# A change to a kernel

A Trainium2 kernel in raw Bass. Each change is traced through the code before it is run; then its result is given, and at the end why.

## The inputs

From the reference program:

~~~python
D_MODEL = 1024
BATCH = 1
SEQ = 512
DEPTH = 2
D_MIX = D_MODEL
W_CONV = D_MIX // 4
W_GLA = D_MIX // 4
W_MLA = D_MIX // 4
W_CFM = D_MIX // 4
SC_WIDTH = 3
GLA_HEADS = 4
GLA_DV = W_GLA // GLA_HEADS
GLA_DK = GLA_DV // 2
GLA_LOWRANK = 16
GLA_TAU = 16.0
GLA_CHUNK = 64
MLA_HEADS = 4
MLA_V_DIM = W_MLA // MLA_HEADS
MLA_NOPE = 64
MLA_ROPE = 32
MLA_Q_RANK = 256
MLA_KV_RANK = 128
ROPE_BASE = 10000.0
Q_BLOCK = 128
CFM_WIDTH = 31
D_FF = 2816
FFN_CONV_WIDTH = 3
DN_ALPHA = (2.0 * DEPTH) ** 0.25
DN_BETA = (8.0 * DEPTH) ** -0.25
EPS = 1e-5
SPLIT_SIZES = (
    W_CONV, W_CONV, W_CONV,
    GLA_HEADS * GLA_DK, GLA_HEADS * GLA_DK, W_GLA, W_GLA,
    GLA_LOWRANK, GLA_LOWRANK,
    MLA_Q_RANK, MLA_KV_RANK, MLA_ROPE,
    2 * W_CFM,
)
D_IN = sum(SPLIT_SIZES)
DEPTH_2 = 1
CTX_LEN = 256
GRID_W = 64
MIX_W = 2 * D_MODEL
SSD_HEADDIM = 64
SSD_W = 3 * MIX_W // 4
SSD_HEADS = SSD_W // SSD_HEADDIM
SSD_GROUPS = 4
SSD_HPG = SSD_HEADS // SSD_GROUPS
SSD_STATE = 128
def setup_inputs(seed=0):
    out = dict(first_inputs(seed))
    for name, value in second_inputs(seed + 1).items():
        if name != "x":
            out[name + "_2"] = value
    return out
def setup_inputs(seed=0):
    import zlib
    import numpy as np
    out = dict(_drawn_inputs(seed))
    spreads = {}
    factors = {'b_gla_a': 8.0,
     'g_gla_head': 6.704,
     'g_mla_q': 6.305,
     'g_mla_kv': 4.272,
     'g_cfm_ln': 5.17,
     'b_cfm_ln': 4.92,
     'g_branch': 3.417,
     'ctx_2': 7.158,
     'c_ctx_2': 8.0,
     'b_mod_2': 2.88,
     'norm1_w_2': 5.312,
     'norm2_w_2': 3.384,
     'conv_b_2': 21.996,
     'd_skip_2': 35.232,
     'ssd_norm_w_2': 6.205,
     'pool_scale_2': 2.799,
     'router_b_2': 6.975,
     'b1_2': 24.877,
     'b2_2': 64.0,
     'final_norm_w_2': 8.148}
    for name, (base, spread) in spreads.items():
        noise = np.random.default_rng([zlib.crc32(name.encode()), seed]).standard_normal(out[name].shape)
        drawn = base * np.exp(spread * noise) if base else spread * noise
        out[name] = jnp.asarray(drawn.astype(out[name].dtype))
    for name, factor in factors.items():
        out[name] = (out[name] * factor).astype(out[name].dtype)
    return out
~~~

## The kernel

This version passes the check below. Parts that the changes do not touch are left out, as marked.

~~~python
from contextlib import ExitStack
import numpy as np
import concourse.bass as bass
from concourse import mybir
P = 128
T = 512
TB = T // P
D = 1024
KD = D // P
DEPTH = 2
D_FF = 2816
KF = D_FF // P
# ... lines 13 to 35 left out
SSD_W = SSD_HEADS * HEAD_W
GW = HPG * HEAD_W
XC = SSD_W // P
SSD_TAPS = 5
DT_W = 2 * SSD_HEADS
EXPERTS = 32
TOP_K = 4
SPLITS = 6
MOE_TILES = 3 * KD
NSPLIT = 3
ACT_SLOTS = 9
ROWS_X = 2 * T
NO_LOGIT = -3e38
# ... lines 49 to 55 stand in the diff
EPS2 = 1e-6
RING = 8
TILE = 1024
TWO_PI = 2.0 * np.pi
WORK = 26016
ROUNDER = float(1.5 * 2 ** 23)
F32 = mybir.dt.float32
F32R = mybir.dt.float32r
# ... lines 64 to 74 left out
CONST_COLS = [("ident", P), ("ones", P), ("ones_d", P), ("ones_mix", P), ("heads64", P), ("upto", P), ("after", P),
# ... lines 76 to 100 left out
    def up(self, *names):
        self.n += 1
        for name in names:
            self.note(*name)
        return 1
# ... lines 106 to 109 left out
def build(nc, io, marks, found):
    with ExitStack() as ctx:
        def sb(name, shape, dt=F32):
            return ctx.enter_context(nc.sbuf_tensor("sb_" + name, shape, dt))
        def sem(name):
            return ctx.enter_context(nc.semaphore(name))
        pe_done, act_done, dve_done = sem("pe_done"), sem("act_done"), sem("dve_done")
        moe_pe_done, moe_act_done, moe_dve_done = sem("moe_pe_done"), sem("moe_act_done"), sem("moe_dve_done")
        moe_pool_done = sem("moe_pool_done")
        pool_done = sem("pool_done")
        s_iota = sem("iota_loaded")
        s_bias = sem("expert_biases_loaded")
# ... lines 122 to 128 left out
        s_freed = sem("weight_parts_used")
        sems = {"pe": pe_done, "act": act_done, "dve": dve_done, "pool": pool_done}
# ... lines 131 to 139 left out
        bank_pairs = [ctx.enter_context(nc.psum_tensor(f"bank{i}", [P, 1024], F32)) for i in range(4)]
        banks = [bank_pairs[i // 2][:, i % 2 * 512:(i % 2 + 1) * 512] for i in range(8)]
        x_rows = nc.dram_tensor("x_rows", (ROWS_X, D), F32, kind="Internal").ap()
        y_rows = nc.dram_tensor("y_rows", (ROWS_X, D), F32, kind="Internal").ap()
# ... lines 144 to 151 left out
        rows_sb = sb("rows", [P, NROWS])
# ... lines 153 to 164 left out
        def const(name):
            a, n = CONST_AT[name]
            return consts[:, a:a + n]
# ... lines 168 to 177 left out
        def region(n):
            place[0] += n
            assert place[0] <= WORK, place
            return work[:, place[0] - n:place[0]]
        def rows(n, t=T):
            return region(n * t).rearrange("p (c t) -> p c t", t=t)
# ... lines 184 to 189 left out
        kc = rows(HEADS)
        qc = rows(HEADS)
        vmla = rows(TB, MIX)
        score = rows(2)
        probs = rows(2)
        pos_i = probs[:, 0, :].bitcast(I32)
        probs_t = region(2 * TB * T).rearrange("p (r s t) -> p r s t", s=TB, t=T)
        negmax, rsum = region(16), region(16)
        turned_at = place[0]
        turned = rows(2)
        place[0] = turned_at
        qdiag = region(2 * HEADS * T).rearrange("p (d j n) -> p d j n", d=2, j=TB)
# ... lines 202 to 204 left out
        dtmp = rows(2)
        khat = region(4 * P).rearrange("p (d r s) -> p d r s", d=2, r=2)
        qhat = region(4 * T).rearrange("p (d r t) -> p d r t", d=2, r=2)
# ... lines 208 to 216 left out
        ubuf = rows(4, T + 2)
        cbuf = rows(4)
        gbuf = rows(2)
# ... lines 220 to 225 left out
        mod_rows = rows(2)
        place[0] = 0
        xtok = rows(TB, SSD_W)
        btok = rows(TB, GROUPS * P)
        y_start = place[0]
        xctx = rows(CB, SSD_W)
        bctx = rows(CB, GROUPS * P)
        place[0] = y_start
        ytok = rows(TB, SSD_W)
        states = rows(2, SSD_W)
        xw_at = place[0]
        xw, xs = region(SSD_W), region(SSD_W)
        seg_at = place[0]
        seg_in = rows(2, HPG * P)
        seg = rows(2, HPG * P)
        cbm = rows(1, GROUPS * P)[:, 0, :]
        dt_raw, dt, la, cs, ecs, etot = (rows(NB, DT_W) for _ in range(6))
# ... lines 243 to 245 left out
        probe = sb("probe", [P, 1])
# ... lines 247 to 276 left out
        act_hi, act_lo = parts("act_hi", KD, P), parts("act_lo", KD, P)
# ... lines 278 to 280 left out
        picks_e = parts("picks_e", TB, 4)
        w_parts = [nc.alloc_sbuf_tensor_at(f"w_part{i}", [P, TILE], F32R, offset=x_at + 4 * i * TILE)[:] for i in range(8)]
        w_parts += [parts(f"w_part{8 + i}", 1, TILE)[:, 0, :] for i in range(2 * SPLITS - 8)]
        w_hi, w_lo = w_parts[0::2], w_parts[1::2]
        biases = parts("biases", 1, 3 * D)[:, 0, :]
        h2 = rows(TB, D)
        pick_first = act_lo[:, 0:TB, :]
        picks_e_first = act_lo[:, TB, 0:4 * TB].rearrange("p (b c) -> p b c", c=4)
# ... lines 289 to 295 stand in the diff
        slots = region(P)
        rank_e = region(TB)
        meta = region(4)
        gate_next, gate_cur = region(1), region(1)
        row_next, passed = region(1), region(4)
        idx_next, idx_cur = region(1).bitcast(I32), region(1).bitcast(I32)
        last_rows = turn_tables[:, 0, :]
        slot_row = region(TB)
        token_row = region(TB)
        iota = region(T)
        logits = rows(TB, EXPERTS + TOP_K)
        marked = rows(TB, EXPERTS + TOP_K)
        top8, sought = rows(TB, 8), rows(TB, 8)
        chosen, gate, rank = rows(TB, EXPERTS), rows(TB, EXPERTS), rows(TB, EXPERTS)
        gate_sum = region(TB)
        n_blk, blk_end, above = region(EXPERTS), region(EXPERTS), region(EXPERTS)
        of_block = region(EXPERTS)
        tab = region(2)
        logits_t = u_part[:, 0, :]
        table_f = rows(4, MAX_BLOCKS + 1)
        table = rows(4, MAX_BLOCKS + 1).bitcast(I32)
# ... lines 317 to 319 left out
        def when(*name):
            return marks[name][1] if marks is not None else 1
        def reached(*name):
            return (sems[marks[name][0]], marks[name][1]) if marks is not None else (pe_done, 1)
        def in_turn(i, *name, more=True, back=0):
            key, count = marks[("moe" if more or back else "moe_last",) + name] if marks is not None else ("pe", 1)
            return i * per_turn(key) + (per_turn(key) * (1 - back) + count)
        def own_turn(i, did):
            return i * per_turn(did.key) + (per_turn(did.key) + did.n)
# ... lines 329 to 335 left out
        def _(sp):
# ... lines 337 to 342 left out
            sp.dma_start(rows_sb[:], io["rows"].to_broadcast([P, NROWS])).then_inc(s_pos, 16)
            n_tiles = io["wstream"].shape[0]
            for n in range(n_tiles):
# ... lines 346 to 348 left out
                if n == RING + 1:
                    sp.wait_ge(dve_done, when("zeros"))
                    zeros = padc[:].rearrange("p a t -> p (a t)")[:, 0:D]
                    sp.dma_start(x_rows[T:, :].rearrange("(g p) d -> p g d", p=P),
                                 zeros.unsqueeze(1).to_broadcast([P, ROWS_X // P - TB, D])).then_inc(s_zero, 16)
# ... lines 354 to 366 left out
            for t in range(RING, MOE_TILES):
# ... lines 368 to 370 left out
            with sp.Fori(0, last) as i:
                e = sp.value_load(table[0:1, 0, bass.ds(i + 1, 1)], min_val=0, max_val=EXPERTS - 1)
                for t in range(MOE_TILES):
                    load(e, t, s_lo, i * MOE_TILES + (MOE_TILES + t + 1 - RING))
# ... lines 375 to 381 left out
        def _(pool):
            pool.wait_ge(pe_done, when("full", "proj", 0, "cq1"))
            pool.dma_start(y_rows.rearrange("(g p) d -> p g d", p=P),
                           padc[:].rearrange("p a t -> p (a t)")[:, 0:D].unsqueeze(1).to_broadcast(
                               [P, ROWS_X // P, D])).then_inc(s_put, 16)
            did = Count("pool", found)
            for l in range(DEPTH):
                pool.wait_ge(dve_done, when("query", l, HEADS - 1))
                nc.gpsimd.memset(qdiag, 0.0).then_inc(pool_done, did.up(("qdiag_zero", l)))
            pool.wait_ge(pe_done, when("full", "up", DEPTH - 1, KF - 1, 1))
            pool.dma_start(hc, io["ctx"].rearrange("p (k t) -> p k t", t=CTX)).then_inc(s_ctx, 16)
            pool.wait_ge(act_done, when("norm_out", ("ln2", DEPTH - 1), KD - 1))
            pool.dma_start(residual.rearrange("p (k t) -> p k t", t=T), hT[:]).then_inc(s_res, 16)
            pool.wait_ge(s_res, 16)
            pool.wait_ge(dve_done, when("gated", Z_BESIDE - 1))
            pool.dma_start(hT[:], residual.rearrange("p (k t) -> p k t", t=T)).then_inc(s_res, 16)
            pool.wait_ge(pe_done, when("full", "yt", MIXED_ORDER[-1]))
            pool.dma_start(iota, io["iota"]).then_inc(s_iota, 16)
# ... lines 400 to 405 stand in the diff
                           allow_small_or_imprecise_dtypes=True).then_inc(pool_done, did.up(("token_row",)))
            pool.wait_ge(pool_done, did.n)
            for i in range(P // EXPERTS):
                r = slice(i * EXPERTS, (i + 1) * EXPERTS)
                nc.gpsimd.tensor_copy(idents[r, :], const("ident")[r, r]).then_inc(pool_done, did.up(("idents",)))
            pool.wait_ge(pool_done, did.n)
            pool.wait_ge(pe_done, when("full", "out2", KD - 1))
            nc.gpsimd.tensor_copy(sel, idents[:, 0:1].to_broadcast([P, P])).then_inc(pool_done,
# ... lines 414 to 433 left out
            pick_slots(did, pool_done, j, e)
            pool.wait_ge(pool_done, did.n)
            for b in range(TB):
                nc.gpsimd.tensor_scalar(pick[:, b, :], slots, rank_e[:, b:b + 1], None,
                    ALU.is_equal).then_inc(pool_done, did.up(("second_pick",)))
            pool.wait_ge(act_done, when("first_meta_kept"))
            nc.gpsimd.tensor_tensor(row_next, meta[:, 0:1], slot_row[:, 0:1], ALU.add).then_inc(pool_done, did.up())
            nc.gpsimd.tensor_tensor(gate_next, meta[:, 1:2], meta[:, 2:3], ALU.add).then_inc(pool_done, did.up())
            pool.wait_ge(pool_done, did.n)
            nc.gpsimd.tensor_copy(idx_next, row_next).then_inc(pool_done, did.up(("first_route",)))
            pool.wait_ge(pool_done, did.n)
# ... lines 445 to 447 left out
            def route(i, more):
                turn_did = Count("pool", found, ("moe" if more else "moe_last",))
                after(turn_did, 0, (moe_pool_done, own_turn(i, turn_did)), (s_put, i * 16 + 16))
                nc.gpsimd.tensor_copy(gate_cur, gate_next).then_inc(moe_pool_done, turn_did.up(("gate_cur",)))
                nc.gpsimd.tensor_copy(idx_cur, idx_next).then_inc(moe_pool_done, turn_did.up())
                if more:
                    e, j = block_of(i, 1)
                    e_then, j_then = block_of(i, 2)
                    pool.wait_ge(moe_pool_done, own_turn(i, turn_did))
                    pool.wait_ge(moe_act_done, in_turn(i, "meta_kept", more=more))
                    nc.gpsimd.tensor_tensor(row_next, meta[:, 0:1], slot_row[:, bass.ds(j, 1)],
                        ALU.add).then_inc(moe_pool_done, turn_did.up())
                    pool.wait_ge(moe_pool_done, own_turn(i, turn_did))
# ... lines 461 to 463 left out
                    after(turn_did, 2, (moe_pool_done, own_turn(i, turn_did)), (moe_pe_done, in_turn(i, "x_t", 1, back=1)))
                    gather()
                    pick_slots(turn_did, moe_pool_done, j_then, e_then)
                    after(turn_did, 1, (moe_pool_done, own_turn(i, turn_did)))
# ... lines 468 to 470 left out
                    pool.wait_ge(moe_pe_done, in_turn(i, "y_bias", more=more))
                    nc.gpsimd.tensor_copy(sel, idents[:, bass.ds(e, 1)].to_broadcast([P, P])).then_inc(
                        moe_pool_done, turn_did.up(("sel",)))
                    after(turn_did, 3, (moe_pool_done, own_turn(i, turn_did)), (moe_act_done, in_turn(i, "y_kept", 1,
                        more=more)))
# ... lines 476 to 483 left out
        def _(pe):
# ... lines 485 to 588 left out
            ident, ones, ones_mix, ones_d = const("ident"), const("ones"), const("ones_mix"), const("ones_d")
# ... lines 590 to 758 left out
                def up(t, c, v):
                    hi, lo = split_tile(t)
                    pe.wait_ge(dve_done, when("w_lo", l, t))
                    out = bank("up", l, c, v)
                    for k in range(KD):
                        three(out, hi, lo, h_hi, h_lo, k, k, k == 0, k == KD - 1,
                              *(("up", l, c, v) if k == KD - 1 else ()))
                    did.note("split_used", l, t)
                    used()
# ... lines 768 to 1110 left out
        def _(act):
            did = Count("act", found)
            norms = []
            def deviation(tag, eps="eps", width=T, scale=1.0, out=None):
# ... lines 1115 to 1122 left out
                nc.scalar.activation(out, bank_of("var", tag)[:, 0:width], ACT.Sqrt, bias=const(eps),
                    scale=scale).then_inc(act_done, did.up(("free", "var", tag), ("deviation", tag)))
# ... lines 1125 to 1147 left out
            for l in range(DEPTH):
# ... lines 1149 to 1171 left out
                for b in range(TB):
                    act.wait_ge(pe_done, when("full", "mv", l, b))
                    act.wait_ge(act_done, did.n)
                    nc.scalar.activation(vmla[:, b, :], bank_of("mv", l, b)[:, 0:MIX], ACT.Copy).then_inc(act_done,
                        did.up(("free", "mv", l, b), ("mv_kept", l, b)))
                def turned_out(i):
# ... lines 1178 to 1180 left out
                    nc.scalar.activation(probs_t[:, h % 2, :, b * P:(b + 1) * P], bank_of("turn", l,
                        i)[:].rearrange("p (s t) -> p s t", t=P), ACT.Copy).then_inc(act_done, did.up(("free",
                        "turn", l, i), ("turned", l, i)))
                def keep_latent(pair):
                    act.wait_ge(pe_done, when("full", "yc", l, pair))
                    act.wait_ge(act_done, did.n)
                    nc.scalar.activation(y[:, 4 + pair, :], bank_of("yc", l, pair)[:],
                        ACT.Copy).then_inc(act_done, did.up(("free", "yc", l, pair), ("yc", l, pair)))
                def keep_values(first):
                    for b in range(first, first + 2):
                        act.wait_ge(pe_done, when("full", "gv", l, b))
                        act.wait_ge(act_done, did.n)
                        nc.scalar.activation(vtok[:, b, :], bank_of("gv", l, b)[:, 0:MIX],
                            ACT.Copy).then_inc(act_done, did.up(("free", "gv", l, b), ("gv_kept", l, b)))
                keep("q", scale=DK ** -0.5)
                for i in range(HEADS * TB):
# ... lines 1197 to 1209 left out
                    if i == DECAY_STEP + 1:
                        for d in range(2):
                            act.wait_ge(dve_done, when("la_abs", l, d))
                            nc.scalar.activation(e_la[:, d, :], e_la[:, d, :], ACT.Exp, scale=-1.0).then_inc(act_done,
# ... lines 1214 to 1225 left out
                for j in range(TB):
                    for d in range(2):
                        act.wait_ge(dve_done, when("kdec_arg", l, j, d))
                        nc.scalar.activation(kdec[:, d], kdec[:, d], ACT.Exp, scale=-1.0).then_inc(act_done,
                            did.up(("kdec_exp", l, j, d)))
                    for d in range(2):
                        if 0 < (TB - 1 - j, j)[d]:
# ... lines 1233 to 1237 left out
                            nc.scalar.activation(khat[:, d, j % 2, :], cpos[:, d, j * P:(j + 1) * P], ACT.Exp,
                                bias=cpos[:, d, a:a + 1], scale=-1.0).then_inc(act_done, did.up())
# ... lines 1240 to 1247 left out
                    for h in range(HEADS):
                        act.wait_ge(pe_done, when("full", "goff", l, j, h))
                        src = bank_of("goff", l, j, h)
                        if j > 0:
                            act.wait_ge(act_done, did.n)
                            nc.scalar.activation(amat(h)[:, j, 0:j * P], src[:, 0:j * P],
                                ACT.Copy).then_inc(act_done, did.up(*([("free", "goff", l, j,
                                h)] if j == TB - 1 else [])))
                        if j < TB - 1:
                            act.wait_ge(act_done, did.n)
                            nc.scalar.activation(amat(h)[:, j, (j + 1) * P:T], src[:, (j + 1) * P:T],
                                ACT.Copy).then_inc(act_done, did.up(("free", "goff", l, j, h)))
# ... lines 1260 to 1262 left out
                nc.scalar.activation(proj[:, SLOT["gg0"], :], proj[:, SLOT["gg0"], :], ACT.Silu).then_inc(act_done,
# ... lines 1264 to 1271 left out
                for c in range(2):
                    act.wait_ge(pe_done, when("full", "yb", l, c))
                    act.wait_ge(act_done, did.n)
                    nc.scalar.activation(proj[:, SLOT["b0"] + c, :], bank_of("yb", l, c)[:],
                        ACT.Copy).then_inc(act_done, did.up(("free", "yb", l, c)))
# ... lines 1277 to 1288 left out
                def round_tile_ff(t):
# ... lines 1290 to 1292 left out
                    nc.scalar.activation(split_hi[t % NSPLIT], ring[:, n % RING, :], ACT.Copy).then_inc(act_done,
# ... lines 1294 to 1301 left out
                def gated(c):
# ... lines 1303 to 1306 left out
                    nc.scalar.activation(gbuf[:, c % 2, :], cbuf[:, 2 * c % 4, :], ACT.Silu).then_inc(act_done,
                        did.up(("silu_ff", l, c)))
                act.wait_ge(dve_done, when("pads_ff", l))
                def round_act_ff(c):
                    act.wait_ge(dve_done, when("prod_ff", l, c))
                    nc.scalar.activation(act_hi_ff[:, c % ACT_SLOTS, :], gbuf[:, c % 2, :], ACT.Copy).then_inc(act_done,
                        did.up(("act_hi_ff", l, c)))
                def keep_mod_rows(c):
# ... lines 1315 to 1317 left out
                    nc.scalar.activation(mod_rows[:, c % 2, :], bank_of("mod_rows", c)[:], ACT.Copy).then_inc(act_done,
                        did.up(("mod_rows_kept", c), ("free", "mod_rows", c)))
                for t, (kind, c, v) in enumerate(FFN_SEQ):
# ... lines 1321 to 1342 left out
                    nc.scalar.activation(ubuf[:, i % 4, 1:T + 1], bank_of("up", l, c, v)[:],
                        ACT.Copy).then_inc(act_done, did.up(("free", "up", l, c, v), ("up_kept", l, c, v)))
# ... lines 1345 to 1362 left out
            for part, at, width in (("x", 0, T), ("c", T, CTX)):
                act.wait_ge(pe_done, when("full", "dt_of", part))
                act.wait_ge(act_done, did.n)
                nc.scalar.activation(dt_t[:, at:at + width], bank_of("dt_of", part)[:, 0:width],
                    ACT.Copy).then_inc(act_done, did.up(("free", "dt_of", part), ("dt_kept",)))
            def convolved_x(c):
# ... lines 1369 to 1371 left out
                nc.scalar.activation(dst, conv_x[:, c % 2], ACT.Silu, bias=col2("conv_b", c)).then_inc(act_done,
# ... lines 1373 to 1378 left out
            def to_tokens(c):
                for kind, n, xd, bd in (("x", TB, xtok, btok), ("c", CB, xctx, bctx)):
# ... lines 1381 to 1383 left out
                    nc.scalar.activation(dst[:, :, o:o + P], bank_of("tok", kind, c)[:,
                        0:n * P].rearrange("p (b m) -> p b m", m=P), ACT.Copy).then_inc(act_done, did.up(("free",
                        "tok", kind, c), ("tokens", kind, c)))
            act.wait_ge(dve_done, when("pads2"))
            def keep_channels(kind, pad, width, c):
# ... lines 1389 to 1392 left out
                nc.scalar.activation(pad[:, c % 2, 2:width + 2], bank_of("chan", kind, c)[:, 0:width],
                    ACT.Copy).then_inc(act_done, did.up(("free", "chan", kind, c), ("chan_kept", kind, c)))
# ... lines 1395 to 1405 left out
            nc.scalar.activation(dt[:], dt[:], ACT.Exp, scale=-1.0).then_inc(act_done, did.up())
            act.wait_ge(act_done, did.n)
            nc.scalar.activation(dt[:], dt[:], ACT.Ln, bias=const("ones")[:, 0:1]).then_inc(act_done,
# ... lines 1409 to 1411 left out
            def pool_out(g):
# ... lines 1413 to 1415 left out
                nc.scalar.activation(pool_raw[g], bank_of("pool", g)[:], ACT.Copy).then_inc(act_done,
# ... lines 1417 to 1424 left out
            nc.scalar.activation(flat(cs), bank_of("cs")[:, 0:NB * DT_W], ACT.Copy).then_inc(act_done,
# ... lines 1426 to 1434 left out
            for s, (d, kind, b) in enumerate(SCAN):
                if s in POOL_BEFORE:
                    pool_out(POOL_BEFORE[s])
                if kind == "x":
# ... lines 1439 to 1442 left out
                    nc.scalar.activation(hT[:, i, :], bank_of("z", *divmod(i, TB))[:], ACT.Copy).then_inc(act_done,
# ... lines 1444 to 1455 left out
            for i in range(Z_BESIDE):
                act.wait_ge(act_done, did.n)
                nc.scalar.activation(hT[:, i, :], hT[:, i, :], ACT.Silu).then_inc(act_done, did.up(("z_silu", i)))
            act.wait_ge(dve_done, when("pool_pads"))
            for g in range(4):
# ... lines 1461 to 1463 left out
                nc.scalar.activation(pool_in[:, g % 2, :, POOL_PAD:POOL_PAD + GRID_W], pool_raw[g].rearrange("p (r t) -> p r t", t=GRID_W), ACT.Copy).then_inc(act_done, did.up(("pool_kept", g)))
# ... lines 1465 to 1469 left out
            for i in range(Z_BESIDE, SSD_W // 512 * TB):
# ... lines 1471 to 1473 left out
                nc.scalar.activation(zs[:, i % 2, :], bank_of("z", *divmod(i, TB))[:], ACT.Silu).then_inc(act_done,
# ... lines 1475 to 1479 left out
            nc.scalar.activation(rs_tok[:], sumsq[:], ACT.Sqrt, bias=const("eps2"),
                scale=1.0 / SSD_W).then_inc(act_done, did.up(("tok_dev",)))
            def round_out2(n):
# ... lines 1483 to 1489 left out
                nc.scalar.activation(out2_hi[n % 3].rearrange("p (j m) -> p j m", m=P),
                    ring[:, r:r + 4, k % 8 * P:(k % 8 + 1) * P], ACT.Copy).then_inc(act_done, did.up(("out2_hi", n)))
            def round_mixed(i):
                k = MIXED_ORDER[i]
                name, scale = (("poolw", k - XC), col2("pool_scale", k - XC)) if k >= XC else (("yt", k),
                    col2("ssd_norm_w", k))
                act.wait_ge(pe_done, when("full", *name))
                nc.scalar.activation(mixed_hi[k], bank_of(*name)[:], ACT.Copy, scale=scale).then_inc(act_done,
# ... lines 1498 to 1502 left out
            for g in range(4):
                act.wait_ge(pe_done, when("full", "z", *divmod(SSD_W // 512 * TB - 1, TB)))
                round_mixed(g)
                if g < 3:
                    round_out2(g)
            for n in range(2 * MIXED):
                if 4 <= n + TURN_AHEAD < MIXED:
                    round_mixed(n + TURN_AHEAD)
# ... lines 1511 to 1517 stand in the diff
                if n in (MIXED + 3, MIXED + 5, MIXED + 7, MIXED + 9):
                    square_out((n - MIXED - 3) // 2)
            for k in range(4, KD):
                square_out(k)
            deviation(("x2",), "eps2")
            shifted(("x2",), xT, xT, KD, lambda k: modv[:, 3 * KD + k, 0:1])
            for b in range(TB):
                if b == TB // 2:
# ... lines 1526 to 1528 left out
                for half in range(2):
                    act.wait_ge(pe_done, when("full", "h2t", b, half))
                    act.wait_ge(act_done, did.n)
                    nc.scalar.activation(h2[:, b, half * 512:(half + 1) * 512], bank_of("h2t", b, half),
                        ACT.Copy).then_inc(act_done, did.up(("h2_row", b, half), ("free", "h2t", b, half)))
            n_tiles = io["wstream"].shape[0]
            by_slot = lambda b: banks[b].rearrange("p (k s) -> p k s", s=P)
            def round_tile(i, t):
                act.wait_ge(s_tile[t % RING], i * (16 * MOE_TILES // RING) + 16 * (n_tiles // RING + t // RING + 1))
                if t >= SPLITS:
                    act.wait_ge(s_freed, i * MOE_TILES + (t + 1 - SPLITS))
                nc.scalar.activation(w_hi[t % SPLITS], ring[:, t % RING, :], ACT.Copy).then_inc(s_hi, 1)
            act.wait_ge(pe_done, when("full", "h2t", TB - 1, 1))
            act.wait_ge(dve_done, when("normed_all", ("x2",)))
            for t in range(SPLITS):
                act.wait_ge(s_tile[t % RING], 16 * (n_tiles // RING + t // RING + 1))
                nc.scalar.activation(w_hi[t % SPLITS], ring[:, t % RING, :], ACT.Copy).then_inc(s_hi, 1)
            for half in range(2):
                act.wait_ge(pe_done, when("first_x_t", half))
                nc.scalar.activation(xg_hi[:, 4 * half:4 * half + 4, :], by_slot((6, 0)[half]),
                    ACT.Copy).then_inc(act_done, did.up(("first_xg_hi", half)))
            act.wait_ge(pe_done, when("first_meta"))
            nc.scalar.activation(meta, banks[7][:, 0:4], ACT.Copy).then_inc(act_done, did.up(("first_meta_kept",)))
            act.wait_ge(dve_done, when("table"))
# ... lines 1553 to 1572 stand in the diff
                        turn_did.up(("meta_kept",)))
                for t in range(KD + SPLITS - 1, KD + SPLITS + 2):
                    round_tile(i, t)
# ... lines 1576 to 1582 stand in the diff
                if more:
                    for half in range(2):
                        act.wait_ge(moe_pe_done, in_turn(i, "x_t", half, more=more))
                        nc.scalar.activation(xg_hi[:, 4 * half:4 * half + 4, :], by_slot((6, 0)[half]),
                            ACT.Copy).then_inc(moe_act_done, turn_did.up(("xg_hi", half)))
                    for t in range(MOE_TILES, MOE_TILES + SPLITS):
                        round_tile(i, t)
                act.wait_ge(s_freed, i * MOE_TILES + MOE_TILES)
                act.wait_ge(moe_pool_done, in_turn(i, "gate_cur", more=more))
                act.wait_ge(s_put, i * 16 + 16)
                for n in range(2):
                    nc.scalar.activation(y_slot[:, n * 512:(n + 1) * 512], banks[4 + n], ACT.Copy,
                        scale=gate_cur).then_inc(moe_act_done, turn_did.up(("y_kept", n)))
                if more:
# ... lines 1597 to 1607 left out
        def _(dve):
# ... lines 1609 to 1626 left out
            def centre(tag, src, n):
# ... lines 1628 to 1630 left out
                for k in range(n):
                    nc.vector.tensor_tensor(src[:, k, :], src[:, k, :], mean[:], ALU.subtract).then_inc(dve_done,
# ... lines 1633 to 1669 left out
            nc.vector.tensor_scalar(ang, ang, const("inv_freq")[both, :], None, ALU.mult).then_inc(dve_done, did.up())
            dve.wait_ge(dve_done, did.n)
            for out, shift in ((sin_t, 0.0), (cos_t, 0.25)):
# ... lines 1673 to 1681 left out
                nc.vector.tensor_scalar(turns, turns, ROUNDER, None, ALU.subtract).then_inc(dve_done, did.up())
# ... lines 1683 to 1702 left out
            for l in range(DEPTH):
# ... lines 1704 to 1749 left out
                def decay(piece):
# ... lines 1751 to 1755 left out
                    if piece == 2:
                        for d in range(2):
                            dve.wait_ge(act_done, when("la_log", l, d))
                            nc.vector.scalar_tensor_tensor(out=z_la[:, d, :], in0=z_la[:, d, :], scalar=0.0,
                                in1=e_la[:, d, :], op0=ALU.min, op1=ALU.subtract).then_inc(dve_done, did.up())
# ... lines 1761 to 1771 left out
                    if piece in (6, 7):
# ... lines 1773 to 1777 left out
                        nc.vector.tensor_tensor(z_la[:, d, :].rearrange("p (n s) -> p n s", s=SUB), pos, anchor,
                            ALU.subtract).then_inc(dve_done, did.up(("qdiag_arg", l, d)))
                    if 9 <= piece < 13:
                        h = piece - 9
                        dve.wait_ge(pool_done, when("qdiag_zero", l))
# ... lines 1783 to 1819 left out
                def key_args(j):
                    for d in range(2):
# ... lines 1822 to 1828 left out
                        nc.vector.tensor_tensor(kdec[:, d], pos.unsqueeze(1).to_broadcast([P, NSUB, P]),
                            anchor.to_broadcast([P, NSUB, P]), ALU.subtract).then_inc(dve_done,
# ... lines 1831 to 1912 left out
                def rest_of_tile_ff(t):
                    n = when("split", l, t)
                    dve.wait_ge(act_done, when("w_hi", l, t))
                    nc.vector.tensor_tensor(split_lo[t % NSPLIT], ring[:, n % RING, :], split_hi[t % NSPLIT].bitcast(F32),
                        ALU.subtract).then_inc(dve_done, did.up(("w_lo", l, t)))
# ... lines 1918 to 2040 left out
            nc.vector.tensor_tensor(flat(wdec), bank_of("total")[:, 0:NB * DT_W], flat(cs),
                ALU.subtract).then_inc(dve_done, did.up(("wdec_arg",)))
# ... lines 2043 to 2153 left out
            def pool_window(g):
# ... lines 2155 to 2175 left out
                nc.vector.tensor_tensor(pooled[:, g, :].rearrange("p (r t) -> p r t", t=GRID_W), pool_s[:,
                    1 - cur, :, inner], u[:, :, inner], ALU.subtract).then_inc(dve_done, did.up(("pooled", g)))
# ... lines 2178 to 2184 left out
            def rest_of_out2(n):
# ... lines 2186 to 2189 left out
                nc.vector.tensor_tensor(out2_lo[n % 3].rearrange("p (j m) -> p j m", m=P),
                    ring[:, r:r + 4, k % 8 * P:(k % 8 + 1) * P],
                    out2_hi[n % 3].bitcast(F32).rearrange("p (j m) -> p j m", m=P), ALU.subtract).then_inc(dve_done,
                    did.up(("out2_lo", n)))
            def rest_of_mixed(i):
                k = MIXED_ORDER[i]
                name, scale = (("poolw", k - XC), col2("pool_scale", k - XC)) if k >= XC else (("yt", k),
                    col2("ssd_norm_w", k))
                dve.wait_ge(act_done, when("mixed_hi", k))
                nc.vector.scalar_tensor_tensor(out=mixed_lo[k], in0=bank_of(*name)[:], scalar=scale,
                    in1=mixed_hi[k].bitcast(F32), op0=ALU.mult, op1=ALU.subtract).then_inc(dve_done,
# ... lines 2201 to 2216 left out
            for n in range(1, 2 * MIXED):
# ... lines 2218 to 2226 left out
                if n == MIXED + 10:
                    dve.wait_ge(act_done, when("biases_hi"))
                    nc.vector.tensor_tensor(biases[32:64, :], biases_raw[32:64, :], biases[32:64, :].bitcast(F32),
                        ALU.subtract).then_inc(dve_done, did.up(("biases",)))
# ... lines 2231 to 2247 left out
            for b in range(TB):
# ... lines 2249 to 2253 left out
                nc.vector.tensor_scalar(gate[:, b, :], logits[:, b, 0:EXPERTS], top8[:, b, 0:1], None,
                    ALU.subtract).then_inc(dve_done, did.up(("logits_less_max",)))
# ... lines 2256 to 2293 left out
            one = const("ones")[:, 0:1]
            dve.wait_ge(pool_done, when("token_row"))
            nc.vector.tensor_tensor_scan(blk_end, one.to_broadcast([P, EXPERTS]), n_blk, float(T), ALU.mult,
# ... lines 2297 to 2307 left out
            nc.vector.tensor_tensor(tab[:, 1:2], slot_row[:, 0:1], tab[:, 1:2], ALU.subtract).then_inc(dve_done, did.up())
            nc.vector.tensor_scalar(tab[:, 0:1], tab[:, 0:1], EXPERTS - 1.0, None, ALU.min).then_inc(dve_done, did.up())
            dve.wait_ge(dve_done, did.n)
            nc.vector.tensor_scalar(tab[:, 1:2], tab[:, 1:2], -float(T), TB - 1.0, ALU.add, ALU.min).then_inc(dve_done,
# ... lines 2312 to 2315 left out
            dve.wait_ge(pool_done, when("token_row"))
# ... lines 2317 to 2322 left out
            nc.vector.tensor_tensor(picks[:, :, :, 2], gate, picks[:, :, :, 1].bitcast(F32), ALU.subtract).then_inc(
# ... lines 2324 to 2330 left out
            for primed, key in ((moe_pe_done, "pe"), (moe_act_done, "act"), (moe_dve_done, "dve"),
# ... lines 2332 to 2336 left out
            by_slot = lambda b: banks[b].rearrange("p (k s) -> p k s", s=P)
            def rest_of_tile(i, t):
                dve.wait_ge(s_hi, i * MOE_TILES + (t + 1))
                nc.vector.tensor_tensor(w_lo[t % SPLITS], ring[:, t % RING, :], w_hi[t % SPLITS].bitcast(F32),
                                        ALU.subtract).then_inc(s_lo, 1)
            def rest_of_first_tile(t):
                dve.wait_ge(s_hi, t + 1)
                nc.vector.tensor_tensor(w_lo[t % SPLITS], ring[:, t % RING, :], w_hi[t % SPLITS].bitcast(F32),
                                        ALU.subtract).then_inc(s_lo, 1)
            for t in range(SPLITS // 2):
                rest_of_first_tile(t)
            for half in range(2):
                c = slice(4 * half, 4 * half + 4)
                dve.wait_ge(act_done, when("first_xg_hi", half))
                nc.vector.tensor_tensor(xg_lo[:, c, :], by_slot((6, 0)[half]), xg_hi[:, c, :].bitcast(F32),
                    ALU.subtract).then_inc(dve_done, did.up(("first_xg_kept",)))
            for t in range(SPLITS // 2, SPLITS):
                rest_of_first_tile(t)
            def expert_block(i, more):
                turn_did = Count("dve", found, ("moe" if more else "moe_last",))
# ... lines 2357 to 2378 stand in the diff
                for t in range(KD + SPLITS - 1, KD + SPLITS + 2):
                    rest_of_tile(i, t)
                rest_of_act(0)
                for t in range(KD + SPLITS + 2, 2 * KD + SPLITS - 1):
                    rest_of_tile(i, t)
                swiglu(1)
                for t in range(2 * KD + SPLITS - 1, 2 * KD + SPLITS + 1):
                    rest_of_tile(i, t)
                rest_of_act(1)
                rest_of_tile(i, 2 * KD + SPLITS + 1)
                if more:
                    for half in range(2):
                        c = slice(4 * half, 4 * half + 4)
                        dve.wait_ge(moe_act_done, in_turn(i, "xg_hi", half, more=more))
                        nc.vector.tensor_tensor(xg_lo[:, c, :], by_slot((6, 0)[half]), xg_hi[:, c, :].bitcast(F32),
                            ALU.subtract).then_inc(moe_dve_done, turn_did.up(("xg_kept", half)))
                    for t in range(MOE_TILES, MOE_TILES + SPLITS):
                        rest_of_tile(i, t)
                    dve.wait_ge(moe_dve_done, own_turn(i, turn_did))
# ... lines 2398 to 2402 left out
            dve.wait_ge(moe_pool_done, in_turn(last, "gate_cur", more=False))
# ... lines 2404 to 2424 left out
MOD_CHUNKS = 6 * D // T
# ... lines 2426 to 2442 left out
def _parts():
    out, left = [], TWO_PI
    for bits in (10, 11, 24):
        e = np.floor(np.log2(left))
        unit = 2.0 ** (e + 1 - bits)
        part = np.floor(left / unit) * unit if bits < 24 else float(np.float32(left))
        out.append(float(part))
# ... lines 2450 to 2454 left out
def _cols(a):
    return np.ascontiguousarray(a.reshape(-1, P).T)
# ... lines 2457 to 2459 left out
def _tiles(w):
    k, m = w.shape[0] // P, w.shape[1] // P
    full = -(-k // 8) * 8
    out = np.zeros((m, full // 8, P, 8, P), w.dtype)
# ... lines 2464 to 2467 left out
def layer_tiles(inp, l):
    w = inp["w_in"][l]
    zeros = lambda n: np.zeros((D, n), w.dtype)
# ... lines 2471 to 2476 left out
    cut["misc"] = np.concatenate([cut["ga"], zeros(32), kr, kr[:, 16:], kr[:, :16]], 1)
# ... lines 2478 to 2485 left out
    up = np.zeros((P, 512), w.dtype)
# ... lines 2487 to 2509 left out
    return np.concatenate([out[n].astype(f) for n, _ in CONST_COLS], 1)
# ... lines 2511 to 2518 left out
def layout(inputs):
# ... lines 2520 to 2530 left out
    rows = [inp["dt_bias_2"], inp["a_log_2"], inp["d_skip_2"], inp["router_b_2"]]
# ... lines 2532 to 2534 left out
    return {"x": np.ascontiguousarray(inp["x"][0].T.reshape(KD, P, T).transpose(1, 0, 2).reshape(P, KD * T)),
            "positions": inp["positions"], "cols": np.concatenate(cols, 1), "consts": constants(),
            "wstream": np.concatenate(tiles, 0), "iota": np.tile(np.arange(T, dtype=np.float32), (P, 1)),
# ... lines 2538 to 2557 left out
~~~

## The check

Each version is built for the chip and then run in the instruction-level simulator with its race detector on. The run must end, and the outputs must be finite and agree with the reference within bounds. A version can fail by a data race, a semaphore race, a deadlock, NaN or inf, wrong values, a read of memory that it has not written, or a refusal by the build. The simulator fills memory that was never written with NaN and refuses most reads of bytes that still belong to an earlier tile. The race detector takes semaphore waits and drains, with what follows from them, as order. Queue order serves between TensorE's matmuls and transposes, except in the row-tile case below; on another engine it does not order a compute instruction's write after an earlier compute instruction's read, whatever the distance. It also counts as data races, when nothing orders them, two engines on one PSUM bank and 32-partition quadrant, reads included; two matmuls from different row tiles of one tiling mode into one bank and quadrant; and two Pool instructions in which different Q7 cores both read or both write the same 16 partitions, the cores being counted from each operand's start partition. A wait on an engine's compute instruction covers its earlier compute instructions. Most reads of SBUF or PSUM bytes last written under another tensor's name are refused, padding included.

## Change 1, to the kernel above

~~~diff
--- before.py
+++ after.py
@@ -49,7 +49,7 @@
 PICKED = 3e38
 SWIGLU_ALPHA = 1.702
 SWIGLU_LIMIT = 7.0
-SIGMOID_LIMIT = float(1.0 / (1.0 + np.exp(-SWIGLU_ALPHA * SWIGLU_LIMIT)))
+SILU_LIMIT = float(SWIGLU_ALPHA * SWIGLU_LIMIT / (1.0 + np.exp(-SWIGLU_ALPHA * SWIGLU_LIMIT)))
 MAX_BLOCKS = T * TOP_K // P + EXPERTS
 ALPHA = (2.0 * DEPTH) ** 0.25
 EPS = 1e-5
@@ -289,7 +289,7 @@
         raw_at = place[0]
         block_rows = region(D)
         y_slot = region(D)
-        g_part, sig = region(D // 2), region(D // 2)
+        silu = rows(2, D // 2)
         u_part = rows(2, D // 2)
         biases_raw = work[:, raw_at:raw_at + 3 * D]
         idents = region(EXPERTS)
@@ -400,6 +400,9 @@
             for half in range(2):
                 for at, name, n in ((0, "b1", 2 * D), (2 * D, "b2", D)):
                     pool.dma_start(biases_raw[half * 32:half * 32 + 32, at:at + n], io[name]).then_inc(s_bias, 16)
+            up_bias = biases_raw[0:64, 0:2 * D].rearrange("p (n two) -> p n two", two=2)[:, :, 1:2]
+            pool.wait_ge(s_bias, 64)
+            nc.gpsimd.tensor_scalar(up_bias, up_bias, 1.0, None, ALU.add).then_inc(pool_done, did.up(("bias_plus_one",)))
             nc.gpsimd.iota(slot_row, pattern=[[P, TB]], base=T, channel_multiplier=1,
                            allow_small_or_imprecise_dtypes=True).then_inc(pool_done, did.up())
             nc.gpsimd.iota(token_row, pattern=[[P, TB]], base=-T, channel_multiplier=1,
@@ -1511,7 +1514,7 @@
                 if n + 3 < 2 * MIXED:
                     round_out2(n + 3)
                 if n == MIXED + 2:
-                    act.wait_ge(s_bias, 64)
+                    act.wait_ge(pool_done, when("bias_plus_one"))
                     act.wait_ge(dve_done, when("biases_cleared"))
                     nc.scalar.activation(biases[0:64, :], biases_raw[0:64, :], ACT.Copy).then_inc(act_done,
                         did.up(("biases_hi",)))
@@ -1553,20 +1556,20 @@
             act.wait_ge(pool_done, when("first_route"))
             def expert_block(i, more):
                 turn_did = Count("act", found, ("moe" if more else "moe_last",))
-                def sigmoid(half):
-                    act.wait_ge(moe_dve_done, in_turn(i, "act", 1, back=1) if half == 0 else in_turn(i, "act", 0, more=more))
+                def gate_silu(half):
+                    act.wait_ge(moe_dve_done, in_turn(i, "act", half, back=1))
                     act.wait_ge(s_freed, i * MOE_TILES + (half + 1) * KD)
-                    nc.scalar.activation(sig, bank_pairs[half][:].rearrange("p (n two) -> p n two", two=2)[:, :, 0],
-                        ACT.Sigmoid, scale=SWIGLU_ALPHA).then_inc(moe_act_done, turn_did.up(("sig", half)))
+                    nc.scalar.activation(silu[:, half, :], bank_pairs[half][:].rearrange("p (n two) -> p n two",
+                        two=2)[:, :, 0], ACT.Silu, scale=SWIGLU_ALPHA).then_inc(moe_act_done, turn_did.up(("silu", half)))
                 def round_act(half):
                     act.wait_ge(moe_pe_done, in_turn(i, "act_t", half, more=more))
-                    nc.scalar.activation(act_hi[:, 4 * half:4 * half + 4, :], by_slot(6 + half),
-                        ACT.Copy).then_inc(moe_act_done, turn_did.up(("act_hi", half)))
-                nc.scalar.activation(probe[0:1, :], const("ones")[0:1, 0:1], ACT.Sigmoid).then_inc(moe_act_done,
+                    nc.scalar.activation(act_hi[:, 4 * half:4 * half + 4, :], by_slot(6 + half), ACT.Copy,
+                        scale=1.0 / SWIGLU_ALPHA).then_inc(moe_act_done, turn_did.up(("act_hi", half)))
+                nc.scalar.activation(probe[0:1, :], const("ones")[0:1, 0:1], ACT.Silu).then_inc(moe_act_done,
                     turn_did.up())
                 for t in range(SPLITS, KD + SPLITS - 1):
                     round_tile(i, t)
-                sigmoid(0)
+                gate_silu(0)
                 if more:
                     act.wait_ge(moe_pe_done, in_turn(i, "meta", more=more))
                     nc.scalar.activation(meta, banks[7][:, 0:4], ACT.Copy).then_inc(moe_act_done,
@@ -1576,7 +1579,7 @@
                 round_act(0)
                 for t in range(KD + SPLITS + 2, 2 * KD + SPLITS - 1):
                     round_tile(i, t)
-                sigmoid(1)
+                gate_silu(1)
                 for t in range(2 * KD + SPLITS - 1, MOE_TILES):
                     round_tile(i, t)
                 round_act(1)
@@ -2357,22 +2360,18 @@
                 def swiglu(half):
                     pairs = bank_pairs[half][:].rearrange("p (n two) -> p n two", two=2)
                     u = u_part[:, half, :]
-                    dve.wait_ge(moe_act_done, in_turn(i, "sig", half, more=more))
-                    nc.vector.tensor_scalar(g_part, pairs[:, :, 0], SWIGLU_LIMIT, None, ALU.min).then_inc(moe_dve_done,
-                        turn_did.up(("g_part", half)))
-                    nc.vector.tensor_scalar(u, pairs[:, :, 1], SWIGLU_LIMIT, -SWIGLU_LIMIT, ALU.min,
+                    dve.wait_ge(moe_act_done, in_turn(i, "silu", half, more=more))
+                    nc.vector.tensor_scalar(u, pairs[:, :, 1], SWIGLU_LIMIT + 1.0, 1.0 - SWIGLU_LIMIT, ALU.min,
                         ALU.max).then_inc(moe_dve_done, turn_did.up())
                     dve.wait_ge(moe_dve_done, own_turn(i, turn_did))
-                    nc.vector.scalar_tensor_tensor(out=u, in0=u, scalar=1.0, in1=g_part, op0=ALU.add,
-                        op1=ALU.mult).then_inc(moe_dve_done, turn_did.up())
-                    dve.wait_ge(moe_dve_done, own_turn(i, turn_did))
-                    nc.vector.scalar_tensor_tensor(out=u, in0=sig, scalar=SIGMOID_LIMIT, in1=u, op0=ALU.min,
+                    nc.vector.scalar_tensor_tensor(out=u, in0=silu[:, half, :], scalar=SILU_LIMIT, in1=u, op0=ALU.min,
                         op1=ALU.mult).then_inc(moe_dve_done, turn_did.up(("act", half)))
                 def rest_of_act(half):
                     c = slice(4 * half, 4 * half + 4)
                     dve.wait_ge(moe_act_done, in_turn(i, "act_hi", half, more=more))
-                    nc.vector.tensor_tensor(act_lo[:, c, :], by_slot(6 + half), act_hi[:, c, :].bitcast(F32),
-                        ALU.subtract).then_inc(moe_dve_done, turn_did.up(("act_lo", half)))
+                    nc.vector.scalar_tensor_tensor(out=act_lo[:, c, :], in0=by_slot(6 + half), scalar=1.0 / SWIGLU_ALPHA,
+                        in1=act_hi[:, c, :].bitcast(F32), op0=ALU.mult, op1=ALU.subtract).then_inc(moe_dve_done,
+                        turn_did.up(("act_lo", half)))
                 for t in range(SPLITS, KD + SPLITS - 1):
                     rest_of_tile(i, t)
                 swiglu(0)
~~~

### Trace

1. Hunks in order.
- H1: `SIGMOID_LIMIT` becomes `SILU_LIMIT`.
- H2: `g_part, sig` (two regions of 512) become `silu = rows(2, D // 2)` in `work`.
- H3: Pool waits `s_bias` 64, adds 1.0 in place to the odd columns of `biases_raw[0:64, 0:2048]`, increments `pool_done` ("bias_plus_one").
- H4: the ScalarE copy into `biases` waits for "bias_plus_one" instead of `s_bias`.
- H5: `gate_silu` writes `silu[:, half, :]` from `bank_pairs[half]`; wait on `moe_dve_done` changed; `round_act` gains a scale; the probe uses Silu.
- H6: call renamed to `gate_silu(1)`.
- H7: `swiglu` drops two VectorE instructions and one wait; new clip bounds; `rest_of_act` becomes `scalar_tensor_tensor`.

2. H2, space. Old 512 + 512 floats, new 2 × 512. `place` advances by 1024 in both, so all later offsets stay. From `raw_at`: `block_rows` 0..1023, `y_slot` 1024..2047, `silu` 2048..3071, `u_part` from 3072. `biases_raw` spans 0..3071, so `silu` aliases its b2 columns. All are views of `work`, one tensor name.

3. Does the first `silu` write overtake readers of `biases_raw[:, 2048:3072]`? The readers are the ScalarE copy ("biases_hi") and the VectorE subtract ("biases"). Before `expert_block`, ScalarE runs `act.wait_ge(dve_done, when("table"))`. "table" is built after the `n == MIXED + 10` subtract in the VectorE program, whose noting line is left out, and a wait covers that engine's earlier instructions. The subtract itself waited `act_done` for "biases_hi". Both reads are ordered ahead of `silu[:, 0, :]` (2048..2559) and `silu[:, 1, :]` (2560..3071).

4. H3, data. Four DMAs (2 halves × 2 names) add 16 each: 64 means all have landed, and 64 is the value the old ScalarE wait used. They write partitions 0..63, columns 0..3071. `up_bias` is [64, 1024, 1], columns 1, 3, …, 2047, all written. The operand is SBUF fp32, legal for Pool; byte stride 8, start aligned to 4.

5. H3, neighbours on Pool. Does the check's rule on Q7 cores bite? Before it: DMA issues, and the last Pool compute is `memset(qdiag, 0.0)`, a write on all partitions from 0, so core k writes its own 16. The new instruction starts at partition 0: cores 0..3 read and write partitions 0..63, each its own. After it, the two `iota` calls write from partition 0 with the same mapping. The `idents` copies start at 0, 32, 64, 96, so their core count shifts, but `pool.wait_ge(pool_done, did.n)` precedes them and `did.n` now includes the new increment. No two cores meet on one 16-partition group unordered.

6. Is the new Pool write ordered after earlier users of those `work` bytes? It follows the DMA completion, and the DMAs follow `pool.wait_ge(pe_done, when("full", "yt", MIXED_ORDER[-1]))`; the add touches a subset of the DMA's bytes, so it inherits that order.

7. H4. ScalarE waits `pool_done` at "bias_plus_one", which follows `s_bias` ≥ 64, so the copy sees the landed and incremented data. VectorE's subtract follows "biases_hi", hence the add too; hi and lo split the same value. `pool_done` counts by mark: memsets 1, 2, add 3, iotas 4, 5; "token_row" resolves through `when`. Cycle? Pool waits only on DMAs it has issued, and the ScalarE wait previously needed the same DMAs. No new loop forms.

8. H5, write-after-read on `silu`. Let N = `per_turn("dve")`, now 4 smaller. `in_turn(i, "act", half, back=1)` = i·N + count, while `own_turn` = i·N + N + n, so this names turn i−1's "act" of the same half. That instruction is the only reader of `silu[:, half, :]`. Turn 0: value count ≤ N, met by the `primed` loop, whose increment line is left out; the old half-0 wait had this form for "act" 1, the larger count. Turn 5, half 1: waits 5N + count, turn 4's last read. Last turn: `back=1` selects the "moe" marks, the kind of the previous turn. The write is closed against its reader each trip.

9. Waits lost in H5. Old half 0 waited for turn i−1's ("act", 1); old half 1 for turn i's ("act", 0). Could ScalarE now meet VectorE on a PSUM bank? `gate_silu(0)` reads banks 0, 1 after `s_freed` ≥ 24i + 8. VectorE's other reads there: previous `swiglu(0)`, covered by the new wait, and "xg_kept" half 1 on bank 0. TensorE must wait for that read before overwriting bank 0, and `s_freed` follows those matmuls; the TensorE lines are left out. The old wait, at ("act", 1), came before "xg_kept" and never covered it. `gate_silu(1)` reads banks 2, 3; VectorE's only printed read of them is the previous turn's `swiglu(1)`, covered. VectorE's `swiglu(0)` on banks 0, 1 is on other banks.

10. Later ScalarE work that leaned on those waits. `round_act(half)` writes `act_hi` after "act_t", which transposes `u` and so follows ("act", half) of this turn; that covers the previous turn's "act_lo" read of `act_hi`. `meta` copy on bank 7 follows TensorE's "meta"; VectorE's bank-7 read ("act_lo" 1, turn i−1) came after ("act", 1) and was not covered by the old wait either, leaving it to TensorE's wait before writing bank 7. `round_tile` has its own `s_tile` and `s_freed` waits.

11. H7, `swiglu`. VectorE reads `pairs[:, :, 1]` after waiting "silu", so ScalarE has left the bank. The `own_turn` wait orders the second instruction after the write of `u`. The mark ("g_part", half) disappears: no printed line refers to it, TensorE's lines being left out. The first write of `u` against the previous transpose's read: "silu" follows `s_freed`, later in TensorE order than the previous "act_t". Both inputs of the final instruction are SBUF from partition 0.

12. `rest_of_act`: one PSUM input, one SBUF input, an immediate scalar, output `act_lo`. The Trainium skill, PSUM — Partial Sum Buffer, allows a VectorE instruction one tensor input from PSUM; met. Shapes [128, 4, 128]. It waits "act_hi", so ScalarE is off bank 6 + half.

13. Values. Old: min(g,7)·min(σ(αg), σ(7α))·(clip(u,−7,7)+1). New: Silu(αg) = αg·σ(αg), rising for g > 0 and negative below, so min with 7α·σ(7α) equals α·min(g,7)·σ(α·min(g,7)). With the bias plus one, u' = u+1 and clip(u', −6, 8) = clip(u,−7,7)+1. Is the 1 added twice, as both partition halves are incremented? Rows 0..31 hold hi(b+1); rows 32..63 become raw − hi = lo(b+1); the sum is b+1 once. Odd columns match `pairs[:, :, 1]`, as b1 lands in those same PSUM columns. Factor α is removed in `act_hi` = round(x/α) and `act_lo` = x/α − hi, both with 1/1.702. b2 is untouched.

14. Probe: Silu of a constant into `probe[0:1, :]`, same operands as before.

15. Weighing. No printed line yields a race, a cycle or a wrong value. The riskiest new access is the `silu[:, 1, :]` write with its weakened wait, closed by `in_turn(i, "act", half, back=1)`; next is the in-place Pool add, closed by `s_bias` 64 and "bias_plus_one". Remaining risk lies in the omitted TensorE waits. A pass is forecast.

Verdict before the run: it passes the check (chance of passing: 82 in 100).

### Result

The version passed the check. It also gave the right result on a Trainium2 chip.

## Why change 1 passed

A near version failed with a data race:

~~~text
PsumBankConflict: PSUM bank conflict (core 0): Activation READ(bank0) and the earlier DVE READ(bank0) both use PSUM bank 0, partitions 0-31, and nothing orders them: the earlier instruction is DVE instruction #1837 and engine Activation is only synchronized with DVE instructions through #1831.
[cut]
~~~

From that version to this one:

~~~diff
--- before.py
+++ after.py
@@ -2361,8 +2361,7 @@
                     pairs = bank_pairs[half][:].rearrange("p (n two) -> p n two", two=2)
                     u = u_part[:, half, :]
-                    dve.wait_ge(s_freed, i * MOE_TILES + (half + 1) * KD)
+                    dve.wait_ge(moe_act_done, in_turn(i, "silu", half, more=more))
                     nc.vector.tensor_scalar(u, pairs[:, :, 1], SWIGLU_LIMIT + 1.0, 1.0 - SWIGLU_LIMIT, ALU.min,
                         ALU.max).then_inc(moe_dve_done, turn_did.up())
-                    dve.wait_ge(moe_act_done, in_turn(i, "silu", half, more=more))
                     dve.wait_ge(moe_dve_done, own_turn(i, turn_did))
                     nc.vector.scalar_tensor_tensor(out=u, in0=silu[:, half, :], scalar=SILU_LIMIT, in1=u, op0=ALU.min,
~~~

The tightest place is PSUM in `swiglu`. ScalarE's `gate_silu` reads the even columns of `bank_pairs[half]` and VectorE's clip reads the odd columns of the same banks. For half 0 these are banks 0 and 1. The deciding rule comes from the check and from the Trainium skill, PSUM — Partial Sum Buffer: two engines on one bank and quadrant collide, read against read and disjoint columns included.

The passing version keeps `dve.wait_ge(moe_act_done, in_turn(i, "silu", half, more=more))` ahead of the clip, so VectorE starts only after the Silu completes.

The near version waited there only on `s_freed` at `i * MOE_TILES + (half + 1) * KD`, the value that also releases `gate_silu`, and put the "silu" wait after the clip. Both engines were freed by one event with no order between them. The message shows an Activation read and a DVE read of bank0, partitions 0-31, with Activation synchronized only through #1831 while the DVE read is #1837. The part shown names no source lines. The pair is likely the half-0 Silu and the half-0 clip. Message and skill page agree; by that page a chip on which the two reads overlap in time would report a collision error and likely read wrong data (not run).

The trace in hindsight. The forecast was right. Step 11 decided it: "VectorE reads `pairs[:, :, 1]` after waiting "silu", so ScalarE has left the bank." Step 15 ranked the `silu[:, 1, :]` write and the Pool add as riskiest; the near run points at the bank order of step 11 instead. Steps 3 (the "table" mark), 8 (the `primed` increment), 9, 10 and 11 (TensorE's waits, any use of "g_part") rested on left-out lines. The pass settles those doubts for the race detector. The chip run separately confirms the values of step 13.

To carry over. When a change rewires an activation in which ScalarE and VectorE read different columns of one PSUM bank, check that one read waits on the other's completion. A shared wait on the producer does not order the two readers.
